# A change to a kernel

A Trainium2 kernel in Tile for eight cores. Each change is traced through the code before it is run; then its result is given, and at the end why.

## The inputs

From the reference program:

~~~python
D_MODEL = 2048
BATCH = 1
SEQ = 512
DEPTH = 1
GRID_W = 64
CTX_LEN = 256
MIX_WIDTH = D_MODEL
HG_WIDTH = MIX_WIDTH // 2
DA_WIDTH = MIX_WIDTH - HG_WIDTH
HG_EXPAND = 128
HG_HEADS = HG_WIDTH // HG_EXPAND
HG_CHUNK = 64
DA_HEAD_DIM = 64
DA_V_DIM = 2 * DA_HEAD_DIM
DA_HEADS = DA_WIDTH // DA_V_DIM
Q_BLOCK = 128
ROPE_BASE = 10000.0
PEER_HEADS = 8
PEER_NKEYS = 128
PEER_EXPERTS = PEER_NKEYS * PEER_NKEYS
PEER_QDIM = 256
PEER_TOPK = 16
PEER_BLOCK = 128
RMS_EPS = 1e-6
IN_WIDTHS = (HG_WIDTH,) * 5 + (DA_WIDTH,) * 3
IN_COLS = sum(IN_WIDTHS)
IN_SPLITS = tuple(int(s) for s in np.cumsum(IN_WIDTHS)[:-1])
kernel_name = 'hybrid_hgrn2_diffattn_peer_block'
F32 = jnp.float32
_drawn_inputs = setup_float32
def setup_float32(seed: int = 0) -> dict:
    key = jax.random.key(0)
    ks = jax.random.split(key, 22)
    L = DEPTH
    def nrm(k, shape, s):
        return jax.random.normal(k, shape, jnp.float32) * s
    return {
        'x': nrm(ks[0], (BATCH, SEQ, D_MODEL), 1.0),
        'c': nrm(ks[1], (BATCH, D_MODEL), 1.0),
        'ctx': nrm(ks[2], (BATCH, CTX_LEN, D_MODEL), 1.0),
        'c_ctx': nrm(ks[3], (D_MODEL,), 1.0),
        'w_ada': nrm(ks[4], (L, D_MODEL, 6 * D_MODEL), 0.5 * D_MODEL ** -0.5),
        'b_ada': nrm(ks[5], (L, 6 * D_MODEL), 0.01),
        'norm1_g': 1.0 + nrm(ks[6], (L, D_MODEL), 0.1),
        'w_in': nrm(ks[7], (L, D_MODEL, IN_COLS), D_MODEL ** -0.5),
        'hg_gamma': nrm(ks[8], (L + 1, 2, HG_WIDTH), 0.5),
        'hg_norm_g': 1.0 + nrm(ks[9], (L, HG_WIDTH), 0.1),
        'da_lambda_q1': nrm(ks[10], (L, DA_HEAD_DIM), 0.1),
        'da_lambda_k1': nrm(ks[11], (L, DA_HEAD_DIM), 0.1),
        'da_lambda_q2': nrm(ks[12], (L, DA_HEAD_DIM), 0.1),
        'da_lambda_k2': nrm(ks[13], (L, DA_HEAD_DIM), 0.1),
        'da_subln_g': 1.0 + nrm(ks[14], (L, DA_WIDTH), 0.1),
        'w_out': nrm(ks[15], (L, MIX_WIDTH, D_MODEL), MIX_WIDTH ** -0.5),
        'norm2_g': 1.0 + nrm(ks[16], (L, D_MODEL), 0.1),
        'peer_w_query': nrm(ks[17], (L, D_MODEL, PEER_HEADS * PEER_QDIM), D_MODEL ** -0.5),
        'peer_sub_keys': nrm(ks[18], (L, PEER_HEADS, 2, PEER_NKEYS, PEER_QDIM // 2), (PEER_QDIM // 2) ** -0.5),
        'peer_u': nrm(ks[19], (L, PEER_EXPERTS, D_MODEL), D_MODEL ** -0.5),
        'peer_v': nrm(ks[20], (L, PEER_EXPERTS, D_MODEL), 0.5),
        'final_norm_g': 1.0 + nrm(ks[21], (D_MODEL,), 0.1),
    }
def setup_float32(seed=0):
    import zlib
    import numpy as np
    out = dict(_drawn_inputs(seed))
    spreads = {}
    factors = {'b_ada': 3.645,
     'hg_gamma': 6.391,
     'hg_norm_g': 3.222,
     'da_lambda_q1': 8.0,
     'da_lambda_q2': 3.856,
     'da_subln_g': 2.776}
    for name, (base, spread) in spreads.items():
        noise = np.random.default_rng([zlib.crc32(name.encode()), seed]).standard_normal(out[name].shape)
        drawn = base * np.exp(spread * noise) if base else spread * noise
        out[name] = __import__('jax').numpy.asarray(drawn.astype(out[name].dtype))
    for name, factor in factors.items():
        out[name] = (out[name] * factor).astype(out[name].dtype)
    return out
def setup_inputs():
    return {k: jnp.asarray(v).astype(jnp.bfloat16) for k, v in setup_float32(0).items()}
~~~

## The kernel

This version passes the check below.

~~~python
import math
import ml_dtypes
import numpy as np
import concourse.bass as bass
from concourse import mybir
BF = mybir.dt.bfloat16
F32 = mybir.dt.float32
U32 = mybir.dt.uint32
U8 = mybir.dt.uint8
ACT = mybir.ActivationFunctionType
OP = mybir.AluOpType
AX = mybir.AxisListType
CORES = ("core_a", "core_b", "hbm")
GROUPS = [list(range(8))]
EPS = 1e-6
LAM_INIT = 0.8 - 0.6 * math.exp(0.0)
def input_shard_spec():
    return {
        "w_out": (None, None, CORES),
        "peer_w_query": (None, None, CORES),
        "peer_sub_keys": (None, CORES, None, None, None),
        "peer_u": (None, CORES, None),
        "peer_v": (None, CORES, None),
    }
def _bf(a):
    return np.ascontiguousarray(a.astype(ml_dtypes.bfloat16))
def _constants():
    row = np.repeat(np.arange(8, dtype=np.float32), 64)
    col = np.tile(np.arange(64, dtype=np.float32), 8)
    inv = (10000.0 ** (-np.arange(16, dtype=np.float32) / 16)).astype(np.float32)
    ang = np.zeros((128, 512), np.float32)
    for p in range(128):
        q = p % 64
        ang[p] = (row if q < 32 else col) * inv[q % 16]
    rot = np.zeros((128, 128), np.float32)
    for m in range(128):
        if m % 32 < 16:
            rot[m + 16, m] = -1.0
        else:
            rot[m - 16, m] = 1.0
    s = np.arange(128)[:, None]
    t = np.arange(128)[None, :]
    fwd = [
        (s < 64) & (t >= 64),
        (s // 64 == t // 64) & (s % 64 < 32) & (t % 64 >= 32),
        (s // 32 == t // 32) & (s % 32 < 16) & (t % 32 >= 16),
        (s // 16 == t // 16) & (s <= t),
    ]
    masks = np.zeros((128, 2, 4, 128), np.uint8)
    for lv in range(4):
        masks[:, 0, lv] = fwd[lv]
        masks[:, 1, lv] = fwd[lv].T
    blk = (np.arange(128)[:, None] // 8 == np.arange(128)[None, :] // 8).astype(np.float32) / 2048
    return dict(
        cos=_bf(np.cos(ang)), sin=_bf(np.sin(ang)), rot=_bf(rot), eye=_bf(np.eye(128)),
        masks=masks, blk=blk,
    )
def kernel(tc, ins, outs):
    nc = tc.nc
    pid = nc.partition_id()
    cst = _constants()
    nc.scalar.preload_act_table_set("natural_log_exp_and_others")
    def const(name):
        return nc.inline_tensor(cst[name], name="k_" + name)
    pools = []
    def open_pool(cm):
        p = cm.__enter__()
        pools.append(cm)
        return p
    def close_pool():
        pools.pop().__exit__(None, None, None)
    ps = open_pool(tc.psum_pool(name="ps", bufs=1))
    base = open_pool(tc.sbuf_pool(name="base", bufs=1))
    BUFS = {"tr": 2, "pj": 2, "ms": 4}
    def bank(tag, shape, dt=F32, name=None):
        return ps.tile(shape, dt, name=name or tag, tag=tag, bufs=BUFS[tag])
    ld = nc.sync.dma_start
    ld2 = nc.scalar.dma_start
    V, S, G = nc.vector, nc.scalar, nc.gpsimd
    mm = nc.tensor.matmul
    order = tc.manual_schedule(engines={mybir.EngineType.PE, mybir.EngineType.SP, mybir.EngineType.Pool})
    order.__enter__()
    vr = base.tile([48, 128], BF, name="vr")
    vr2 = base.tile([20, 128], BF, name="vr2")
    eye = base.tile([128, 128], BF, name="eye")
    ld(out=vr[0:16], in_=ins["c"][0].rearrange("(k p) -> k p", p=128))
    ld(out=vr[16:32], in_=ins["c_ctx"].rearrange("(k p) -> k p", p=128))
    ld2(out=eye[:], in_=const("eye")[:])
    ld2(out=vr[32:48], in_=ins["norm1_g"][0].rearrange("(k p) -> k p", p=128))
    ld2(
        out=vr2[0:12],
        in_=ins["b_ada"][0].rearrange("(s r t p) -> s r t p", s=6, r=8, t=2)[:, bass.ds(pid, 1)],
    )
    ld2(out=vr2[12:14], in_=ins["norm2_g"][0].rearrange("(r t p) -> r t p", r=8, t=2)[bass.ds(pid, 1)])
    ld2(out=vr2[14:15], in_=ins["hg_norm_g"][0].rearrange("(r p) -> r p", p=128)[bass.ds(pid, 1)])
    ld2(out=vr2[15:16], in_=ins["da_subln_g"][0].rearrange("(r p) -> r p", p=128)[bass.ds(pid, 1)])
    ld2(
        out=vr2[16:20],
        in_=ins["hg_gamma"].rearrange("l d (r p) -> (l d) r p", p=128)[:, bass.ds(pid, 1)],
    )
    eps = base.tile([128, 1], F32, name="eps")
    V.memset(eps[:], EPS)
    mhalf = base.tile([128, 1], F32, name="mhalf")
    V.memset(mhalf[:], -0.5)
    ones = base.tile([128, 128], BF, name="ones")
    V.memset(ones[:], 1.0)
    mean128 = base.tile([128, 128], BF, name="mean128")
    V.memset(mean128[:], 1.0 / 128)
    mean8 = base.tile([8, 128], F32, name="mean8")
    V.memset(mean8[:], 1.0 / 2048)
    def rsqrt(out, in_):
        S.activation(out=out, in_=in_, func=ACT.Ln, bias=eps[0 : out.shape[0]])
        S.activation(out=out, in_=out, func=ACT.Exp, scale=-0.5)
    def sigmoid(e):
        S.activation(out=e, in_=e, func=ACT.Ln, bias=1.0)
        S.activation(out=e, in_=e, func=ACT.Exp, scale=-1.0)
    wv = ins["w_ada"][0].rearrange("(k p) (s r c) -> p k s r c", p=128, s=6, r=8)
    wi = ins["w_in"][0].rearrange("(k p) (s r c) -> p k s r c", p=128, s=8, r=8)
    uv = ins["peer_u"][0].rearrange("(e p) d -> p e d", p=128)
    vv = ins["peer_v"][0].rearrange("(e p) d -> p e d", p=128)
    adac = base.tile([128, 6, 2, 2], F32, name="adac")
    def w8(name):
        return base.tile([128, 16, 256], BF, name=name, tag="w8", bufs=2)
    def us_tile(shape, name):
        return base.tile(shape, BF, name=name, tag="us", bufs=3)
    def uv_tile(shape, name):
        return base.tile(shape, BF, name=name, tag="uv", bufs=16)
    def ada_load(seg):
        ws = []
        for h in range(2):
            w = uv_tile([128, 8, 256], "wada")
            ld(out=w[:].unsqueeze(2), in_=wv[:, h * 8 : h * 8 + 8, seg, bass.ds(pid, 1), :])
            ws.append(w)
        return ws
    wload_ins = []
    def wload(s):
        w = uv_tile([128, 16, 128], "wi")
        wload_ins.append(ld(out=w[:].unsqueeze(2), in_=wi[:, :, s, bass.ds(pid, 1), :]))
        return w
    us = {}
    def u_load(e):
        us[e] = us_tile([128, 2048], "us") if e in (5, 6, 7, 15) else uv_tile([128, 2048], "ur")
        ld(out=us[e][:], in_=uv[:, e])
    hT = base.tile([128, 16, 768], BF, name="hT", tag="hT")
    C = open_pool(tc.sbuf_pool(name="C", bufs=1))
    msk = C.tile([128, 2, 4, 128], U8, name="msk")
    rot = C.tile([128, 128], BF, name="rot")
    cosT = C.tile([128, 512], BF, name="cosT")
    sinT = C.tile([128, 512], BF, name="sinT")
    lamv = C.tile([128, 4, 64], BF, name="lamv")
    rst = C.tile([128, 768], BF, name="rst")
    G.memset(rst[:], 1.0)
    G.memset(rst[:].rearrange("p (i t) -> p i t", t=128)[:, :, 0:1], 0.0)
    nrm = open_pool(tc.sbuf_pool(name="nrm", bufs=1))
    xo = nrm.tile([96, 2048], BF, name="xo")
    ld(out=xo[0:64], in_=ins["x"][0, bass.ds(pid * 64, 64)])
    ld(out=xo[64:96], in_=ins["ctx"][0, bass.ds(pid * 32, 32)])
    wa0 = ada_load(0)
    wa1 = ada_load(1)
    wq = wload(0)
    vps = bank("ms", [128, 48], BF)
    nc.tensor.transpose(vps[:], vr[:], eye[0:48, 0:48])
    vps2 = bank("ms", [128, 20], BF)
    nc.tensor.transpose(vps2[:], vr2[:], eye[0:20, 0:20])
    vc = base.tile([128, 48], F32, name="vc")
    V.tensor_copy(out=vc[:], in_=vps[:])
    sg = base.tile([128, 32], F32, name="sg")
    S.activation(out=sg[:], in_=vc[:, 0:32], func=ACT.Exp, scale=-1.0)
    sigmoid(sg[:])
    cact = base.tile([128, 16, 2], BF, name="cact")
    V.tensor_tensor(
        out=cact[:].rearrange("p k j -> p j k"),
        in0=vc[:, 0:32].rearrange("p (j k) -> p j k", j=2),
        in1=sg[:].rearrange("p (j k) -> p j k", j=2),
        op=OP.mult,
    )
    vc2 = base.tile([128, 20], F32, name="vc2")
    V.tensor_copy(out=vc2[:], in_=vps2[:])
    b_ada = vc2[:, 0:12]
    n2g = vc2[:, 12:14]
    hgn = vc2[:, 14:15]
    lbt = base.tile([128, 2], F32, name="lbt")
    V.tensor_tensor(out=lbt[:], in0=vc2[:, 16:18], in1=vc2[:, 18:20], op=OP.subtract)
    S.activation(out=lbt[:], in_=lbt[:], func=ACT.Exp, scale=-1.0)
    sigmoid(lbt[:])
    lb = lbt[:]
    def ada(seg, w):
        acc = bank("ms", [128, 2, 2])
        for t in range(2):
            for k in range(16):
                mm(acc[:, t], lhsT=w[k // 8][:, k % 8, t * 128 : t * 128 + 128], rhs=cact[:, k], start=k == 0, stop=k == 15)
        V.tensor_tensor(
            out=adac[:, seg],
            in0=acc[:],
            in1=b_ada[:, seg * 2 : seg * 2 + 2].unsqueeze(2).to_broadcast([128, 2, 2]),
            op=OP.add,
        )
    ss = nrm.tile([96, 3], F32, name="ss")
    junk = nrm.tile([96, 1280], BF, name="junk")
    S.activation(out=junk[:], in_=xo[:, 0:1280], func=ACT.Square, scale=2048 ** -0.5, accum_out=ss[:, 0:1])
    junk2 = nrm.tile([96, 768], BF, name="junk2")
    V.scalar_tensor_tensor(
        out=junk2[:], in0=xo[:, 1280:], scalar=1.0 / 2048, in1=xo[:, 1280:], op0=OP.mult, op1=OP.mult,
        accum_out=ss[:, 1:2],
    )
    V.tensor_tensor(out=ss[:, 2:3], in0=ss[:, 0:1], in1=ss[:, 1:2], op=OP.add)
    rs = nrm.tile([96, 1], F32, name="rs")
    rsqrt(rs[:], ss[:, 2:3])
    xn = nrm.tile([96, 2048], BF, name="xn")
    V.tensor_scalar_mul(out=xn[:], in0=xo[:], scalar1=rs[:])
    sl = nrm.tile([128, 2, 8, 64], BF, name="sl")
    sc_ = nrm.tile([128, 16, 32], BF, name="sc_")
    xtp = [bank("tr", [128, 8, 96], BF) for _ in range(2)]
    for h in range(2):
        for k in range(8):
            d = (h * 8 + k) * 128
            nc.tensor.transpose(xtp[h][:, k], xn[:, d : d + 128], eye[0:96, 0:96])
        (V.tensor_copy, S.copy)[h](out=sl[:, h], in_=xtp[h][:, :, 0:64])
    ada(0, wa0)
    ada(1, wa1)
    adaall = base.tile([128, 8, 8], F32, name="adaall")
    asend = base.tile([128, 8], F32, name="asend")
    V.tensor_copy(out=asend[:], in_=adac[:, 0:2].rearrange("p s t j -> p (s t j)"))
    rl = nrm.tile([128, 2, 8, 8, 64], BF, name="rl")
    rc = nrm.tile([128, 8, 16, 32], BF, name="rc")
    with tc.collective(replica_groups=GROUPS, shared_outs=[adaall[:], rl[:, 0], rl[:, 1]], sems=3) as cc:
        n0 = cc.remote_dma_broadcast_einops(adaall[:], asend[:], remote_sem=cc.sems[0], repeat="R p c -> S p R c")
        n1 = [
            cc.remote_dma_broadcast_einops(
                rl[:, h].rearrange("p r k t -> p r (k t)"), sl[:, h].rearrange("p k t -> p (k t)"),
                remote_sem=cc.sems[1 + h], repeat="R p c -> S p R c",
            )
            for h in range(2)
        ]
        cc.wait_inc(cc.sems[0], n0, acquire=[adaall[:]])
        for h in range(2):
            cc.wait_inc(cc.sems[1 + h], n1[h], acquire=[rl[:, h]])
    wps = bank("pj", [128, 128])
    for _ in range(64):
        mm(wps[:], lhsT=eye[:], rhs=eye[:], start=True, stop=True)
    av = adaall[:].rearrange("p r (s t j) -> p s j r t", s=2, t=2)
    sh1 = base.tile([128, 2, 16], F32, name="sh1")
    m1 = base.tile([128, 2, 16], F32, name="m1")
    for j in range(2):
        V.tensor_copy(out=sh1[:, j].rearrange("p (r t) -> p r t", t=2), in_=av[:, 0, j])
        got = V.scalar_tensor_tensor(
            out=m1[:, j].rearrange("p (r t) -> p r t", t=2),
            in0=av[:, 1, j],
            scalar=1.0,
            in1=vc[:, 32:48].rearrange("p (r t) -> p r t", t=2),
            op0=OP.add,
            op1=OP.mult,
        )
    wzf = wload(1)
    def after(ins_, first):
        tc.add_manual_dep(
            ins_.ins, first.ins.name, mybir.DependencyInfo(mybir.DependencyClass.Sync, mybir.DependencyReason.DATA),
            reason="leave the DMA rings free for the exchange",
        )
    after(wload_ins[-1], got)
    def modulate(k, j):
        lo, hi = ((256, 768), (0, 256))[j]
        src = rc[:, :, k] if j else rl[:, k // 8, :, k % 8]
        out = hT[:, k, lo:hi].rearrange("p (r t) -> p r t", r=8)
        if k % 2:
            op = S.activation(
                out=out, in_=src, func=ACT.Identity, scale=m1[:, j, k : k + 1], bias=sh1[:, j, k : k + 1]
            )
        else:
            op = V.tensor_scalar(
                out=out, in0=src, scalar1=m1[:, j, k : k + 1], scalar2=sh1[:, j, k : k + 1], op0=OP.mult, op1=OP.add
            )
        return op
    for h in range(2):
        after(S.copy(out=sc_[:, h * 8 : h * 8 + 8], in_=xtp[h][:, :, 64:96]), got)
    for k in range(16):
        mod = modulate(k, 0)
    with tc.collective(replica_groups=GROUPS, shared_outs=[rc[:]], sems=1) as cc:
        n = cc.remote_dma_broadcast_einops(
            rc[:].rearrange("p r k t -> p r (k t)"), sc_[:].rearrange("p k t -> p (k t)"),
            remote_sem=cc.sems[0], repeat="R p c -> S p R c",
        )
        cc.wait_inc(cc.sems[0], n, acquire=[rc[:]])
    wzb = wload(2)
    after(wload_ins[-1], mod)
    wdk = wload(6)
    ld(out=rot[:], in_=const("rot")[:])
    ld(out=cosT[:], in_=const("cos")[:])
    ld(out=sinT[:], in_=const("sin")[:])
    wdq = wload(5)
    ld(out=msk[:], in_=const("masks")[:])
    for i, n in enumerate(("da_lambda_q1", "da_lambda_k1", "da_lambda_q2", "da_lambda_k2")):
        ld(out=lamv[:, i], in_=ins[n][0:1, :].to_broadcast([128, 64]))
    wi_, wv_, wg = [wload(i) for i in (3, 7, 4)]
    q_lat = bank("pj", [128, 512])
    for k in range(16):
        mm(q_lat[:], lhsT=wq[:, k], rhs=hT[:, k, 256:768], start=k == 0, stop=k == 15)
    for k in range(16):
        modulate(k, 1)
    zf_lat, zf_cx = bank("pj", [128, 512]), bank("ms", [128, 256])
    for k in range(16):
        mm(zf_lat[:], lhsT=wzf[:, k], rhs=hT[:, k, 256:768], start=k == 0, stop=k == 15)
    for k in range(16):
        mm(zf_cx[:], lhsT=wzf[:, k], rhs=hT[:, k, 0:256], start=k == 0, stop=k == 15)
    close_pool()
    def proj(w, ctx, mid=None):
        lat = bank("pj", [128, 512])
        cx = bank("ms", [128, 256]) if ctx else None
        for k in range(16):
            if mid is not None and k == 8:
                mid()
            mm(lat[:], lhsT=w[:, k], rhs=hT[:, k, 256:768], start=k == 0, stop=k == 15)
            if ctx:
                mm(cx[:], lhsT=w[:, k], rhs=hT[:, k, 0:256], start=k == 0, stop=k == 15)
        return lat, cx
    H = open_pool(tc.sbuf_pool(name="H", bufs=1))
    def f512(name):
        return H.tile([128, 512], F32, name=name, tag="f512", bufs=4)
    def f768(name):
        return H.tile([128, 768], F32, name=name, tag="f768", bufs=3)
    xc = us_tile([128, 4, 256], "xc")
    ld(
        out=xc[:].unsqueeze(2),
        in_=ins["x"][0].rearrange("(t p) (r c) -> p t r c", p=128, r=8)[:, :, bass.ds(pid, 1), :],
    )
    wo = w8("wo")
    ld(out=wo[:], in_=ins["w_out"][0].rearrange("(k p) c -> p k c", p=128))
    wa2, wa3, wa4, wa5 = [ada_load(seg) for seg in range(2, 6)]
    skr = base.tile([128, 2, 128], BF, name="skr")
    ld(out=skr[:], in_=ins["peer_sub_keys"][0, 0].rearrange("j n d -> n j d"))
    wqy = w8("wqy")
    ld(out=wqy[:], in_=ins["peer_w_query"][0].rearrange("(k p) c -> p k c", p=128))
    for e in range(15):
        u_load(e)
    blk = base.tile([128, 128], F32, name="blk")
    ld(out=blk[:], in_=const("blk")[:])
    fng = base.tile([128, 256], BF, name="fng")
    for j in range(16):
        ld(out=fng[j * 8 : j * 8 + 8], in_=ins["final_norm_g"].rearrange("(p d) -> p d", p=8))
    u_load(15)
    oml = base.tile([128, 2], F32, name="oml")
    V.tensor_scalar(out=oml[:], in0=lb, scalar1=-1.0, scalar2=1.0, op0=OP.mult, op1=OP.add)
    noml = base.tile([128, 2], F32, name="noml")
    V.tensor_scalar(out=noml[:], in0=lb, scalar1=1.0, scalar2=-1.0, op0=OP.mult, op1=OP.add)
    sbn = base.tile([128, 1], F32, name="sbn")
    V.tensor_scalar_mul(out=sbn[:], in0=vc2[:, 15:16], scalar1=1.0 - LAM_INIT)
    def silu(lat, out, scale=None):
        e = f512("sil")
        S.activation(out=e[:], in_=lat[:], func=ACT.Exp, scale=-1.0)
        sigmoid(e[:])
        if scale is None:
            V.tensor_tensor(out=out, in0=lat[:], in1=e[:], op=OP.mult)
        else:
            V.scalar_tensor_tensor(out=out, in0=lat[:], scalar=scale, in1=e[:], op0=OP.mult, op1=OP.mult)
    class Dir:
        pass
    def hg_prep(d, lat, cx):
        D = Dir()
        D.d = d
        D.fw = fw = d == 0
        s_ = f768("sig")
        S.activation(out=s_[:, 256:768], in_=lat[:], func=ACT.Exp, scale=-1.0)
        S.activation(out=s_[:, 0:256], in_=cx[:], func=ACT.Exp, scale=-1.0)
        sigmoid(s_[:])
        D.kk = H.tile([128, 768], BF, name="kk", bufs=2)
        V.tensor_scalar(
            out=D.kk[:], in0=s_[:], scalar1=noml[:, d : d + 1], scalar2=oml[:, d : d + 1], op0=OP.mult, op1=OP.add
        )
        S.activation(out=s_[:], in_=s_[:], func=ACT.Ln, scale=oml[:, d : d + 1], bias=lb[:, d : d + 1])
        D.cum = cum = f768("cum")
        if fw:
            V.tensor_tensor_scan(out=cum[:], data0=rst[:], data1=s_[:], initial=0.0, op0=OP.mult, op1=OP.add)
        else:
            V.tensor_tensor_scan(
                out=cum[:, ::-1], data0=rst[:], data1=s_[:, ::-1], initial=0.0, op0=OP.mult, op1=OP.add
            )
        return D
    def hg_states_prep(D, first=None):
        c3 = D.cum[:].rearrange("p (i t) -> p i t", t=128)
        tot = c3[:, :, 127] if D.fw else c3[:, :, 0]
        D.etot = H.tile([128, 6], F32, name="etot", bufs=2)
        et = S.activation(out=D.etot[:], in_=tot, func=ACT.Exp)
        dk2 = f768("dk2")
        dk = G.tensor_tensor(
            out=dk2[:].rearrange("p (i t) -> p i t", t=128), in0=tot.unsqueeze(2).to_broadcast([128, 6, 128]),
            in1=c3, op=OP.subtract,
        )
        if first is not None:
            after(et, first)
            after(dk, first)
        ek2 = H.tile([128, 768], BF, name="ek2", bufs=2)
        S.activation(out=ek2[:], in_=dk2[:], func=ACT.Exp)
        D.k2 = H.tile([128, 768], BF, name="k2", bufs=2)
        G.tensor_tensor(out=D.k2[:], in0=D.kk[:], in1=ek2[:], op=OP.mult)
        e0 = H.tile([128, 512], BF, name="e0", bufs=2)
        S.activation(out=e0[:], in_=D.cum[:, 256:768], func=ACT.Exp)
        D.q0 = H.tile([128, 512], BF, name="q0", bufs=2)
        G.tensor_tensor(out=D.q0[:], in0=qh[:], in1=e0[:], op=OP.mult)
    def hg_level(D, lv):
        fw = D.fw
        if lv == 0:
            D.lev = {}
            D.sc = H.tile([128, 4, 128], BF, name="sc", bufs=2)
            G.memset(D.sc[:], 0.0)
        half = (64, 32, 16, 8)[lv]
        nb = 512 // (2 * half)
        cb = D.cum[:, 256:768].rearrange("p (b t) -> p b t", b=nb)
        ref = cb[:, :, half - 1 : half] if fw else cb[:, :, half : half + 1]
        refh = ref.to_broadcast([128, nb, half])
        dt_ = f512("df")
        df = dt_[:].rearrange("p (b t) -> p b t", b=nb)
        eq = H.tile([128, 512], BF, name="eq", bufs=3)
        if lv < 3:
            lo, hi = cb[:, :, 0:half], cb[:, :, half:]
            G.tensor_tensor(out=df[:, :, 0:half], in0=refh if fw else lo, in1=lo if fw else refh, op=OP.subtract)
            G.tensor_tensor(out=df[:, :, half:], in0=hi if fw else refh, in1=refh if fw else hi, op=OP.subtract)
            S.activation(out=eq[:], in_=dt_[:], func=ACT.Exp)
            ek = eq
            tsl = slice(half, 2 * half) if fw else slice(0, half)
        else:
            V.tensor_tensor(out=df, in0=cb, in1=ref.to_broadcast([128, nb, 2 * half]), op=OP.subtract)
            V.tensor_scalar(out=dt_[:], in0=dt_[:], scalar1=80.0, scalar2=-80.0, op0=OP.min, op1=OP.max)
            S.activation(out=eq[:], in_=dt_[:], func=ACT.Exp)
            ek = H.tile([128, 512], BF, name="exk")
            S.activation(out=ek[:], in_=dt_[:], func=ACT.Exp, scale=-1.0)
            tsl = slice(0, 2 * half)
        w = tsl.stop - tsl.start
        kl = H.tile([128, 512], BF, name="kl", bufs=4)
        V.tensor_tensor(out=kl[:], in0=D.kk[:, 256:768], in1=ek[:], op=OP.mult)
        ql = H.tile([128, nb, w], BF, name="ql%d" % (lv // 3), bufs=3 - 2 * (lv // 3))
        V.tensor_tensor(
            out=ql[:], in0=qh[:].rearrange("p (b t) -> p b t", b=nb)[:, :, tsl],
            in1=eq[:].rearrange("p (b t) -> p b t", b=nb)[:, :, tsl], op=OP.mult,
        )
        D.lev[lv] = nb // 4, w, tsl, kl, ql
    def hg_score(D, lv):
        nbt, w, tsl, kl, ql = D.lev[lv]
        sp = bank("ms", [128, 4, nbt * w])
        for i in range(4):
            mm(
                sp[:, i], lhsT=kl[:, i * 128 : i * 128 + 128],
                rhs=ql[:, i * nbt : (i + 1) * nbt].rearrange("p b t -> p (b t)"), start=True, stop=True,
            )
        def v4(ap):
            return ap.rearrange("p i (b t) -> p i b t", b=nbt)
        V.copy_predicated(
            out=v4(D.sc[:])[:, :, :, tsl],
            mask=msk[:, D.d, lv].rearrange("p (b t) -> p b t", b=nbt)[:, :, tsl].unsqueeze(1).to_broadcast([128, 4, nbt, w]),
            data=v4(sp[:]),
        )
    def k2_transpose(D):
        D.order = [0, 1, 2, 3, 4] if D.fw else [1, 0, 5, 4, 3]
        k2p = bank("tr", [128, 5, 128], BF)
        for n, i in enumerate(D.order):
            nc.tensor.transpose(k2p[:, n], D.k2[:, i * 128 : i * 128 + 128], eye[:])
        D.k2T = H.tile([128, 5, 128], BF, name="k2T", bufs=2)
        S.copy(out=D.k2T[:], in_=k2p[:])
    def hg_states(D):
        D.st = []
        ups = [bank("ms", [128, 4, 128]), bank("ms", [128, 1, 128])]
        for n, i in enumerate(D.order):
            mm(ups[n // 4][:, n % 4], lhsT=D.k2T[:, n], rhs=iv[:, i, 0], start=True, stop=True)
        prev = None
        for n, i in enumerate(D.order):
            up = ups[n // 4][:, n % 4]
            cur = H.tile([128, 128], F32, name="st%d" % D.d, bufs=2)
            if prev is None:
                V.tensor_copy(out=cur[:], in_=up)
            else:
                V.scalar_tensor_tensor(
                    out=cur[:], in0=prev[:], scalar=D.etot[:, i : i + 1], in1=up, op0=OP.mult, op1=OP.add
                )
            prev = cur
            if n >= 1:
                sb = H.tile([128, 128], BF, name="sb%d%d" % (D.d, n))
                G.tensor_copy(out=sb[:], in_=cur[:])
                D.st.append(sb)
    kT = H.tile([128, 768], BF, name="kT")
    qT = H.tile([128, 512], BF, name="qT")
    def rope_in(lat):
        raw = H.tile([128, 512], BF, name="rraw", bufs=2)
        return raw, S.copy(out=raw[:], in_=lat[:])
    def rope(raw, out):
        rp = bank("ms", [128, 512])
        mm(rp[:], lhsT=rot[:], rhs=raw[:], start=True, stop=True)
        t1 = f512("rt1")
        V.tensor_tensor(out=t1[:], in0=rp[:], in1=sinT[:], op=OP.mult)
        t2 = f512("rt2")
        G.tensor_tensor(out=t2[:], in0=raw[:], in1=cosT[:], op=OP.mult)
        V.tensor_tensor(out=out, in0=t1[:], in1=t2[:], op=OP.add)
    prs = {}
    def da_score(t, m):
        sp = [bank("ms", [128, 512]), bank("ms", [128, 256])]
        lq = qT[m * 64 : m * 64 + 64, t * 128 : t * 128 + 128]
        mm(sp[0][:], lhsT=lq, rhs=kT[m * 64 : m * 64 + 64, 0:512], start=True, stop=True)
        mm(sp[1][:], lhsT=lq, rhs=kT[m * 64 : m * 64 + 64, 512:768], start=True, stop=True)
        mx = H.tile([128, 2], F32, name="mx", bufs=4)
        V.reduce_max(out=mx[:, 0:1], in_=sp[0][:], axis=AX.X)
        V.reduce_max(out=mx[:, 1:2], in_=sp[1][:], axis=AX.X)
        nb_ = H.tile([128, 1], F32, name="nb", bufs=4)
        V.tensor_scalar(
            out=nb_[:], in0=mx[:, 0:1], scalar1=mx[:, 1:2], scalar2=-0.125, op0=OP.max, op1=OP.mult
        )
        p_ = H.tile([128, 768], BF, name="p", tag="p", bufs=4)
        z_ = H.tile([128, 2], F32, name="z", bufs=4)
        S.activation(out=p_[:, 0:512], in_=sp[0][:], func=ACT.Exp, scale=0.125, bias=nb_[:], accum_out=z_[:, 0:1])
        last_exp = S.activation(out=p_[:, 512:768], in_=sp[1][:], func=ACT.Exp, scale=0.125, bias=nb_[:], accum_out=z_[:, 1:2])
        rz = H.tile([128, 1], F32, name="rz", bufs=4)
        V.tensor_tensor(out=rz[:], in0=z_[:, 0:1], in1=z_[:, 1:2], op=OP.add)
        V.reciprocal(out=rz[:], in_=rz[:])
        prs[t, m] = p_, rz
        if m == 1:
            p0, r0 = prs[t, 0]
            G.tensor_scalar(out=p_[:], in0=p_[:], scalar1=rz[:], scalar2=lam[:], op0=OP.mult, op1=OP.mult)
            V.scalar_tensor_tensor(out=p0[:], in0=p0[:], scalar=r0[:], in1=p_[:], op0=OP.mult, op1=OP.subtract)
        return last_exp
    pTs = {}
    def da_transpose(t):
        pd = prs[t, 0][0]
        tp = bank("tr", [128, 6, 128], BF)
        for j in range(6):
            nc.tensor.transpose(tp[:, j], pd[:, j * 128 : j * 128 + 128], eye[:])
        pTs[t] = H.tile([128, 6, 128], BF, name="pT", bufs=4)
        S.copy(out=pTs[t][:], in_=tp[:])
    iv = H.tile([128, 6, 2, 128], BF, name="iv")
    def iv_proj(t, mid=None):
        pv = bank("pj", [128, 2, 128])
        for a, w in enumerate((wi_, wv_)):
            if a == 1 and mid is not None:
                mid()
            for k in range(16):
                mm(pv[:, a], lhsT=hT[:, k, t * 128 : t * 128 + 128], rhs=w[:, k], start=k == 0, stop=k == 15)
        S.copy(out=iv[:, t], in_=pv[:])
    uT = {}
    def u_transpose(e, engines=(S.copy, V.tensor_copy)):
        ut = uT[e] = uv_tile([128, 16, 128], "ut")
        for h in range(2):
            tp = bank("tr", [128, 8, 128], BF)
            for k in range(8):
                nc.tensor.transpose(tp[:, k], us[e][:, (h * 8 + k) * 128 : (h * 8 + k + 1) * 128], eye[:])
            engines[h](out=ut[:, h * 8 : h * 8 + 8], in_=tp[:])
    qh = H.tile([128, 512], BF, name="qh")
    silu(q_lat, qh[:])
    D0 = hg_prep(0, zf_lat, zf_cx)
    for lv in range(4):
        hg_level(D0, lv)
    lat, cx = proj(wzb, True)
    D1 = hg_prep(1, lat, cx)
    lat, cx = proj(wdk, True)
    raw_k, _ = rope_in(lat)
    S.copy(out=kT[:, 0:256], in_=cx[:])
    lat, _ = proj(wdq, False, lambda: rope(raw_k, kT[:, 256:768]))
    raw_q, rawq_copy = rope_in(lat)
    for lv in range(4):
        hg_score(D0, lv)
    rope(raw_q, qT[:])
    for lv in range(4):
        hg_level(D1, lv)
    iv_proj(0)
    iv_proj(1)
    hg_states_prep(D0)
    lj = H.tile([128, 2, 64], F32, name="lj")
    ls = H.tile([128, 2], F32, name="ls")
    after(V.tensor_tensor(out=lj[:], in0=lamv[:, 0::2], in1=lamv[:, 1::2], op=OP.mult), rawq_copy)
    V.reduce_sum(out=ls[:], in_=lj[:], axis=AX.X)
    S.activation(out=ls[:], in_=ls[:], func=ACT.Exp)
    lam = H.tile([128, 1], F32, name="lam")
    V.scalar_tensor_tensor(
        out=lam[:], in0=ls[:, 0:1], scalar=LAM_INIT, in1=ls[:, 1:2], op0=OP.add, op1=OP.subtract
    )
    def g_half(h):
        for k in range(h * 8, h * 8 + 8):
            mm(g_lat[:], lhsT=wg[:, k], rhs=hT[:, k, 256:768], start=k == 0, stop=k == 15)
    gs = H.tile([128, 512], F32, name="gs")
    da_score(0, 0)
    iv_proj(2, lambda: da_score(0, 1))
    g_lat = bank("pj", [128, 512])
    g_half(0)
    da_score(1, 0)
    g_half(1)
    hg_states_prep(D1, da_score(1, 1))
    silu(g_lat, gs[:], hgn)
    iv_proj(3)
    da_transpose(0)
    hg_score(D1, 0)
    da_score(2, 0)
    hg_score(D1, 1)
    iv_proj(4, lambda: da_score(2, 1))
    ada(2, wa2)
    da_transpose(1)
    da_score(3, 0)
    hg_score(D1, 2)
    iv_proj(5, lambda: da_score(3, 1))
    hg_score(D1, 3)
    ada(3, wa3)
    da_transpose(2)
    xcT = base.tile([128, 2, 512], BF, name="xcT")
    tp = bank("tr", [128, 2, 512], BF)
    for a in range(2):
        for t in range(4):
            nc.tensor.transpose(tp[:, a, t * 128 : t * 128 + 128], xc[:, t, a * 128 : a * 128 + 128], eye[:])
    S.copy(out=xcT[:], in_=tp[:])
    k2_transpose(D0)
    k2_transpose(D1)
    ada(4, wa4)
    hg_states(D0)
    hg_states(D1)
    da_transpose(3)
    ap_ = bank("pj", [128, 512])
    for t in range(4):
        for j in range(6):
            mm(ap_[:, t * 128 : t * 128 + 128], lhsT=iv[:, j, 1], rhs=pTs[t][:, j], start=j == 0, stop=j == 5)
    mix = base.tile([128, 2, 512], BF, name="mix")
    hold = base.tile([128, 12288], BF, name="hold", tag="hT")
    big = hold[:, 0:8192].rearrange("p (a r c) -> p a r c", a=2, r=8)
    ior = hold[:, 8192:10240].rearrange("p (i t) -> p i t", t=16)
    def head_sq(o):
        sq = H.tile([128, 512], BF, name="osq", bufs=2)
        S.activation(out=sq[:], in_=o, func=ACT.Square)
        return sq
    def head_rms(sq):
        mp = bank("ms", [128, 512])
        mm(mp[:], lhsT=mean128[:], rhs=sq[:], start=True, stop=True)
        r = f512("orr")
        rsqrt(r[:], mp[:])
        return r
    def gather_mix(a):
        with tc.collective(replica_groups=GROUPS, shared_outs=[big[:, a]], sems=1) as cc:
            n = cc.remote_dma_broadcast_einops(
                big[:, a], mix[:, a], remote_sem=cc.sems[0], repeat="R p c -> S p R c"
            )
            cc.wait_inc(cc.sems[0], n, acquire=[big[:, a]])
    sq = head_sq(ap_[:])
    op_ = bank("pj", [128, 4, 128])
    for z in range(4):
        n = 0
        for D in (D0, D1):
            j = z if D.fw else 3 - z
            mm(op_[:, z], lhsT=iv[:, z + 2, 0], rhs=D.sc[:, z], start=n == 0, stop=False)
            mm(op_[:, z], lhsT=D.st[j][:], rhs=D.q0[:, z * 128 : z * 128 + 128], start=False, stop=n == 1)
            n += 1
    of = op_[:].rearrange("p i t -> p (i t)")
    r = head_rms(sq)
    ada(5, wa5)
    sq = head_sq(of)
    V.scalar_tensor_tensor(out=mix[:, 1], in0=ap_[:], scalar=sbn[:], in1=r[:], op0=OP.mult, op1=OP.mult)
    gather_mix(1)
    u_transpose(0)
    r = head_rms(sq)
    V.tensor_tensor(out=gs[:], in0=of, in1=gs[:], op=OP.mult)
    mixed = V.tensor_tensor(out=mix[:, 0], in0=gs[:], in1=r[:], op=OP.mult)
    gather_mix(0)
    u_transpose(1)
    u_transpose(2)
    m2 = base.tile([128, 2], F32, name="m2")
    V.scalar_tensor_tensor(out=m2[:], in0=adac[:, 4, :, 0], scalar=1.0, in1=n2g, op0=OP.add, op1=OP.mult)
    close_pool()
    close_pool()
    late = open_pool(tc.sbuf_pool(name="late", bufs=1))
    def b2(shape, dt, name):
        return late.tile(shape, dt, name=name, tag="b2", bufs=3)
    x1T = late.tile([128, 2, 512], F32, name="x1T")
    xps = [bank("pj", [128, 512]) for _ in range(2)]
    def out_proj(h, first):
        for a in range(2):
            for r_ in range(8):
                mm(
                    xps[a][:], lhsT=wo[:, h * 8 + r_, a * 128 : a * 128 + 128], rhs=big[:, h, r_],
                    start=first and r_ == 0, stop=not first and r_ == 7,
                )
    u_transpose(3)
    out_proj(1, True)
    u_transpose(4)
    out_proj(0, False)
    skp = bank("tr", [128, 2, 128], BF)
    for j in range(2):
        nc.tensor.transpose(skp[:, j], skr[:, j], eye[:])
    skT = base.tile([128, 2, 128], BF, name="skT")
    S.copy(out=skT[:], in_=skp[:])
    sq = b2([128, 2, 512], BF, "xsq")
    ssp = bank("ms", [1, 512])
    for a in range(2):
        V.scalar_tensor_tensor(
            out=x1T[:, a], in0=xps[a][:], scalar=adac[:, 2, a, 0:1], in1=xcT[:, a], op0=OP.mult, op1=OP.add
        )
        S.activation(out=sq[:, a], in_=x1T[:, a], func=ACT.Square)
        mm(ssp[:], lhsT=ones[:, 0:1], rhs=sq[:, a], start=a == 0, stop=a == 1)
    ssr = b2([1, 512], F32, "ssr")
    S.copy(out=ssr[:], in_=ssp[:])
    ssa = b2([8, 512], F32, "ssa")
    with tc.collective(replica_groups=GROUPS, shared_outs=[ssa[:]], sems=1) as cc:
        n = cc.remote_dma_broadcast_einops(ssa[:], ssr[:], remote_sem=cc.sems[0], repeat="R p c -> S (R p) c")
        cc.wait_inc(cc.sems[0], n, acquire=[ssa[:]])
    u_transpose(5, (V.tensor_copy, V.tensor_copy))
    rsp = bank("ms", [128, 512])
    mm(rsp[:], lhsT=mean8[:], rhs=ssa[:], start=True, stop=True)
    rx = b2([128, 512], F32, "rx")
    rsqrt(rx[:], rsp[:])
    def xch(shape, name):
        return late.tile(shape, BF, name=name, tag="xch", bufs=3)
    h2 = xch([128, 2, 8, 512], "h2")
    hs = b2([128, 2, 512], BF, "hs")
    for a in range(2):
        hx = b2([128, 512], F32, "hx")
        V.tensor_tensor(out=hx[:], in0=x1T[:, a], in1=rx[:], op=OP.mult)
        V.tensor_scalar(
            out=hs[:, a], in0=hx[:], scalar1=m2[:, a : a + 1], scalar2=adac[:, 3, a, 0:1], op0=OP.mult, op1=OP.add
        )
    u_transpose(6, (S.copy, S.copy))
    with tc.collective(replica_groups=GROUPS, shared_outs=[h2[:, 0], h2[:, 1]], sems=2) as cc:
        for a in range(2):
            n = cc.remote_dma_broadcast_einops(
                h2[:, a], hs[:, a], remote_sem=cc.sems[a], repeat="R p c -> S p R c"
            )
            cc.wait_inc(cc.sems[a], n, acquire=[h2[:, a]])
    for e in range(7, 13):
        u_transpose(e)
    def h2k(k):
        return h2[:, k % 2, k // 2]
    qb = b2([128, 2, 512], BF, "qb")
    qps = [bank("ms", [128, 512]) for _ in range(2)]
    for a in range(2):
        for j in range(2):
            for k in range(a, 16, 2):
                mm(qps[j][:], lhsT=wqy[:, k, j * 128 : j * 128 + 128], rhs=h2k(k), start=k == 0, stop=k == 15)
    for j in range(2):
        S.copy(out=qb[:, j], in_=qps[j][:])
    s_sb = late.tile([128, 4, 2, 128], F32, name="s_sb")
    for g in range(2):
        sp = bank("ms", [128, 2, 2, 128])
        for t2 in range(2):
            t = g * 2 + t2
            for j in range(2):
                mm(sp[:, t2, j], lhsT=qb[:, j, t * 128 : t * 128 + 128], rhs=skT[:, j], start=True, stop=True)
        S.copy(out=s_sb[:, g * 2 : g * 2 + 2], in_=sp[:])
    io16 = late.tile([128, 16], BF, name="io16")
    G.iota(io16[:], pattern=[[1, 16]], base=0, channel_multiplier=0, allow_small_or_imprecise_dtypes=True)
    it = G.iota(ior, pattern=[[1, 128], [0, 16]], base=0, channel_multiplier=0, allow_small_or_imprecise_dtypes=True)
    tc.add_manual_dep(
        it.ins, mixed.ins.name, mybir.DependencyInfo(mybir.DependencyClass.Sync, mybir.DependencyReason.DATA),
        reason="keep the long iota off the path to the exchange",
    )
    sv = late.tile([128, 4, 2, 16], F32, name="sv")
    si = late.tile([128, 4, 2, 16], U32, name="si")
    best = late.tile([128, 4, 16], F32, name="best")
    ci = late.tile([128, 4, 16], U32, name="ci")
    def top16(vals, idx, src, n):
        wk = late.tile([128, n], F32, name="wk%d" % n, bufs=2)
        V.max(out=vals[:, 0:8], in_=src)
        V.match_replace(out=wk[:], in_to_replace=vals[:, 0:8], in_values=src, imm_value=-3.0e38)
        V.max_index(out=idx[:, 0:8], in_max=vals[:, 0:8], in_values=src)
        V.max(out=vals[:, 8:16], in_=wk[:])
        V.max_index(out=idx[:, 8:16], in_max=vals[:, 8:16], in_values=wk[:])
    for t in range(4):
        for j in range(2):
            top16(sv[:, t, j], si[:, t, j], s_sb[:, t, j], 128)
        cand = late.tile([128, 16, 16], F32, name="cand", bufs=2)
        G.tensor_tensor(
            out=cand[:],
            in0=sv[:, t, 0].unsqueeze(2).to_broadcast([128, 16, 16]),
            in1=sv[:, t, 1].unsqueeze(1).to_broadcast([128, 16, 16]),
            op=OP.add,
        )
        top16(best[:, t], ci[:, t], cand[:].rearrange("p a b -> p (a b)"), 256)
    pay = late.tile([128, 4, 3, 16], BF, name="pay")
    sif = late.tile([128, 4, 2, 16], BF, name="sif")
    V.tensor_copy(out=sif[:], in_=si[:])
    cu = late.tile([128, 4, 16], U32, name="cu")
    for j in range(2):
        if j == 0:
            V.tensor_single_scalar(out=cu[:], in_=ci[:], scalar=4, op=OP.logical_shift_right)
        else:
            V.tensor_single_scalar(out=cu[:], in_=ci[:], scalar=15, op=OP.bitwise_and)
        cf = late.tile([128, 64], BF, name="cf", bufs=2)
        V.tensor_copy(out=cf[:], in_=cu[:].rearrange("p t k -> p (t k)"))
        eq = b2([128, 64, 16], BF, "eq")
        V.tensor_tensor(
            out=eq[:], in0=cf[:].unsqueeze(2).to_broadcast([128, 64, 16]),
            in1=io16[:].unsqueeze(1).to_broadcast([128, 64, 16]), op=OP.is_equal,
        )
        for t in range(4):
            V.tensor_tensor(
                out=eq[:, t * 16 : t * 16 + 16], in0=eq[:, t * 16 : t * 16 + 16],
                in1=sif[:, t, j].unsqueeze(1).to_broadcast([128, 16, 16]), op=OP.mult,
            )
        with nc.allow_low_precision("indices below 128 are exact in bf16"):
            V.reduce_sum(out=pay[:, :, j], in_=eq[:].rearrange("p (t k) a -> p t k a", t=4), axis=AX.X)
    gx = late.tile([128, 4, 16], F32, name="gx")
    V.tensor_tensor(out=gx[:], in0=best[:], in1=best[:, :, 0:1].to_broadcast([128, 4, 16]), op=OP.subtract)
    S.activation(out=gx[:], in_=gx[:], func=ACT.Exp)
    gz = late.tile([128, 4], F32, name="gz")
    V.reduce_sum(out=gz[:], in_=gx[:], axis=AX.X)
    V.reciprocal(out=gz[:], in_=gz[:])
    V.tensor_tensor(out=pay[:, :, 2], in0=gx[:], in1=gz[:].unsqueeze(2).to_broadcast([128, 4, 16]), op=OP.mult)
    act = xch([128, 16, 512], "act")
    vt = []
    def up(e):
        apz = bank("pj", [128, 512])
        for k in range(16):
            mm(apz[:], lhsT=uT[e][:, k], rhs=h2k(k), start=k == 0, stop=k == 15)
        S.activation(out=act[:, e], in_=apz[:], func=ACT.Gelu)
        v_ = uv_tile([128, 2048], "vt")
        ld(out=v_[:], in_=vv[:, e])
        vt.append(v_)
    up(0)
    u_transpose(13, (S.copy, S.copy))
    up(1)
    u_transpose(14, (S.copy, S.copy))
    up(2)
    u_transpose(15, (S.copy, S.copy))
    x1s = b2([128, 4, 256], BF, "x1s")
    x1b = b2([128, 2, 512], BF, "x1b")
    G.tensor_copy(out=x1b[:], in_=x1T[:])
    for a in range(2):
        tp = bank("tr", [128, 4, 128], BF)
        for t in range(4):
            nc.tensor.transpose(tp[:, t], x1b[:, a, t * 128 : t * 128 + 128], eye[:])
        S.copy(out=x1s[:, :, a * 128 : a * 128 + 128], in_=tp[:])
    g2b = late.tile([128, 2, 16], BF, name="g2b")
    V.tensor_copy(out=g2b[:], in_=adac[:, 5, :, 0:1].to_broadcast([128, 2, 16]))
    g2s = late.tile([16, 256], F32, name="g2s")
    gpp = bank("ms", [16, 256])
    for a in range(2):
        mm(gpp[:, a * 128 : a * 128 + 128], lhsT=g2b[:, a], rhs=eye[:], start=True, stop=True)
    V.tensor_copy(out=g2s[:], in_=gpp[:])
    x1o = late.tile([128, 4, 256], BF, name="x1o")
    g2o = late.tile([128, 256], F32, name="g2o")
    with tc.collective(replica_groups=GROUPS, shared_outs=[x1o[:], g2o[:]], sems=1) as cc:
        n = cc.remote_dma_broadcast_einops(
            x1o[:], x1s[:], remote_sem=cc.sems[0], rearrange="R (S j) t d -> S (j R) t d"
        )
        n += cc.remote_dma_broadcast_einops(g2o[:], g2s[:], remote_sem=cc.sems[0], repeat="R j d -> S (j R) d")
        cc.wait_inc(cc.sems[0], n, acquire=[x1o[:], g2o[:]])
    for e in range(3, 9):
        up(e)
    payr = late.tile([16, 4, 3, 8, 16], BF, name="payr")
    with tc.collective(replica_groups=GROUPS, shared_outs=[payr[:]], sems=1) as cc:
        n = cc.remote_dma_broadcast_einops(
            payr[:], pay[:], remote_sem=cc.sems[0], rearrange="R (S j) t f k -> S j t f R k"
        )
        cc.wait_inc(cc.sems[0], n, acquire=[payr[:]])
    ptp = bank("ms", [128, 3, 4, 16], BF)
    for f in range(3):
        for t in range(4):
            nc.tensor.transpose(ptp[:, f, t], payr[:, t, f].rearrange("j r k -> j (r k)"), eye[0:16, 0:16])
    pt_ = late.tile([128, 3, 64], BF, name="pt_")
    V.tensor_copy(out=pt_[:], in_=ptp[:].rearrange("p f t j -> p f (t j)"))
    gsd = xch([128, 8, 16, 64], "gsd")
    gview = gsd[:].rearrange("p c i t -> p t (c i)")
    def gates(w):
        o1 = base.tile([128, 128, 16], BF, name="o1", tag="w8", bufs=2)
        o2 = base.tile([128, 128, 16], BF, name="o2", tag="w8", bufs=2)
        pv = [pt_[:, f, w * 16 : w * 16 + 16].unsqueeze(1).to_broadcast([128, 128, 16]) for f in range(3)]
        V.tensor_tensor(out=o2[:], in0=pv[1], in1=ior, op=OP.is_equal)
        V.tensor_tensor(out=o1[:], in0=pv[0], in1=ior, op=OP.is_equal)
        V.tensor_tensor(out=o1[:], in0=pv[2], in1=o1[:], op=OP.mult)
        for q in range(4):
            gp = bank("ms", [128, 4, 128])
            for z in range(4):
                mm(gp[:, z], lhsT=o2[:, :, q * 4 + z], rhs=o1[:, :, q * 4 + z], start=True, stop=True)
            t = w * 16 + q * 4
            (V.tensor_copy if q % 2 else S.copy)(out=gview[:, t : t + 4], in_=gp[:])
    for w in range(4):
        up(9 + w)
        gates(w)
    grv = hold[:, 0:8192].rearrange("p (r i t) -> p r i t", r=8, i=16)
    with tc.collective(replica_groups=GROUPS, shared_outs=[grv], sems=1) as cc:
        n = cc.remote_dma_broadcast_einops(grv, gsd[:], remote_sem=cc.sems[0], rearrange="R p S i t -> S p R i t")
        cc.wait_inc(cc.sems[0], n, acquire=[grv])
    for e in range(13, 16):
        up(e)
    for e in range(16):
        V.tensor_tensor(
            out=act[:, e].rearrange("p (t r j) -> p t r j", t=4, r=8),
            in0=act[:, e].rearrange("p (t r j) -> p t r j", t=4, r=8),
            in1=grv[:, :, e].rearrange("p r (t j) -> p t r j", t=4),
            op=OP.mult,
        )
    order.__exit__(None, None, None)
    order = tc.manual_schedule()
    order.__enter__()
    S.preload_act_table_set("natural_log_exp_and_others")
    class Tail:
        pass
    def start(t, pieces):
        T = Tail()
        T.t, T.n, T.lo = t, 0, 0
        T.pieces = pieces
        T.f = late.tile([128, 256], F32, name="f", bufs=2)
        T.fs = late.tile([128, 4], F32, name="fs", bufs=2)
        return T
    def down(T, w, cols, mid, at):
        yb = [bank(tag, [128, 512]) for tag in ("pj", "ms", "pj", "ms")[: len(cols)]]
        for e in range(16):
            if e == at:
                mid()
            for b, rhs in zip(yb, cols):
                mm(b[:], lhsT=act[:, e, T.t * 128 : T.t * 128 + 128], rhs=rhs(e), start=e == 0, stop=e == 15)
        part = us_tile([128, len(cols) * 512], "part")
        for n, b in enumerate(yb):
            (V.tensor_copy if n % 2 else S.copy)(out=part[:, n * 512 : n * 512 + 512], in_=b[:])
        T.red = late.tile([128, w], BF, name="red", tag="red", bufs=2)
        with tc.collective(replica_groups=GROUPS, shared_outs=[T.red[:]], shared_ins=[part[:]], sems=1) as cc:
            k = cc.remote_dma_broadcast_einops(
                T.red[:], part[:], remote_sem=cc.sems[0], reduce="R (S j) (p d) -> S (j p) d", op=OP.add,
                sizes={"p": 8},
            )
            cc.wait_inc(cc.sems[0], k, acquire=[T.red[:]], acquire_for_writing=[part[:]])
    def collect(T):
        w = T.red.shape[1]
        fh = T.f[:, T.lo : T.lo + w]
        V.tensor_tensor(out=fh, in0=T.red[:], in1=g2o[:, T.lo : T.lo + w], op=OP.mult)
        V.tensor_tensor(out=fh, in0=fh, in1=x1o[:, T.t, T.lo : T.lo + w], op=OP.add)
        fj = late.tile([128, 256], BF, name="fj", bufs=2)
        V.scalar_tensor_tensor(
            out=fj[:, 0:w], in0=fh, scalar=1.0, in1=fh, op0=OP.mult, op1=OP.mult, accum_out=T.fs[:, T.n : T.n + 1]
        )
        T.n += 1
        T.lo += w
    def finish(T):
        fp = bank("tr", [128, 1])
        for n in range(T.pieces):
            mm(fp[:], lhsT=blk[:], rhs=T.fs[:, n : n + 1], start=n == 0, stop=n == T.pieces - 1)
        fr = late.tile([128, 1], F32, name="fr", bufs=2)
        rsqrt(fr[:], fp[:])
        fo = late.tile([128, 256], BF, name="fo", bufs=2)
        V.scalar_tensor_tensor(out=fo[:], in0=T.f[:], scalar=fr[:], in1=fng[:], op0=OP.mult, op1=OP.mult)
        fa = us_tile([128, 8, 256], "fa")
        with tc.collective(replica_groups=GROUPS, shared_outs=[fa[:]], sems=1) as cc:
            k = cc.remote_dma_broadcast_einops(fa[:], fo[:], remote_sem=cc.sems[0], repeat="R q d -> S q R d")
            cc.wait_inc(cc.sems[0], k, acquire=[fa[:]])
        ld(
            out=outs[0][0, T.t * 128 : T.t * 128 + 128].rearrange("(r j) (p d) -> (j p) r d", r=8, p=8),
            in_=fa[:],
        )
    def full(e, dc):
        return vt[e][:, dc * 512 : dc * 512 + 512]
    def quarter(e, h, q):
        return vt[e][:].rearrange("p (c h d) -> p c h d", c=8, h=2)[:, q * 4 : q * 4 + 4, h]
    last = None
    def settle():
        if last is not None:
            collect(last)
            finish(last)
    for t in range(3):
        T = start(t, 1)
        down(T, 256, [lambda e, dc=dc: full(e, dc) for dc in range(4)], settle, 8)
        last = T
    T = start(3, 2)
    down(T, 128, [lambda e, q=q: quarter(e, 0, q) for q in range(2)], settle, 14)
    down(T, 128, [lambda e, q=q: quarter(e, 1, q) for q in range(2)], lambda: collect(T), 10)
    collect(T)
    finish(T)
    order.__exit__(None, None, None)
    while pools:
        close_pool()
~~~

## The check

Each version is built for the chip and then run in the instruction-level simulator with its race detector on. The run must end, and the outputs must be finite and agree with the reference within bounds. A version can fail by a data race, a semaphore race, a deadlock, NaN or inf, wrong values, a read of memory that it has not written, or a refusal by the build. The simulator fills memory that was never written with NaN and refuses most reads of bytes that still belong to an earlier tile. Tile gives a tile its slot at its first write; tiles of one tag take their slots in the order in which the code first writes them, while other ready work may be reordered; a deadlock over slots is found when the kernel is built.

## Change 1, to the kernel above

~~~diff
--- before.py
+++ after.py
@@ -433,9 +433,9 @@
             in1=eq[:].rearrange("p (b t) -> p b t", b=nb)[:, :, tsl], op=OP.mult,
         )
         D.lev[lv] = nb // 4, w, tsl, kl, ql
-    def hg_score(D, lv):
+    def hg_score(D, lv, tag="ms"):
         nbt, w, tsl, kl, ql = D.lev[lv]
-        sp = bank("ms", [128, 4, nbt * w])
+        sp = bank(tag, [128, 4, nbt * w])
         for i in range(4):
             mm(
                 sp[:, i], lhsT=kl[:, i * 128 : i * 128 + 128],
@@ -511,7 +511,7 @@
         prs[t, m] = p_, rz
         if m == 1:
             p0, r0 = prs[t, 0]
-            G.tensor_scalar(out=p_[:], in0=p_[:], scalar1=rz[:], scalar2=lam[:], op0=OP.mult, op1=OP.mult)
+            (V if t == 3 else G).tensor_scalar(out=p_[:], in0=p_[:], scalar1=rz[:], scalar2=lam[:], op0=OP.mult, op1=OP.mult)
             V.scalar_tensor_tensor(out=p0[:], in0=p0[:], scalar=r0[:], in1=p_[:], op0=OP.mult, op1=OP.subtract)
         return last_exp
     pTs = {}
@@ -580,31 +580,23 @@
     g_half(1)
     hg_states_prep(D1, da_score(1, 1))
     silu(g_lat, gs[:], hgn)
-    iv_proj(3)
-    da_transpose(0)
-    hg_score(D1, 0)
-    da_score(2, 0)
-    hg_score(D1, 1)
-    iv_proj(4, lambda: da_score(2, 1))
+    iv_proj(3, lambda: (da_transpose(0), da_score(2, 0)))
+    hg_score(D1, 0, "tr")
+    da_score(2, 1)
+    iv_proj(4, lambda: da_transpose(1))
+    da_score(3, 0)
+    hg_score(D1, 1, "tr")
+    iv_proj(5, lambda: da_score(3, 1))
+    hg_score(D1, 2, "tr")
+    hg_score(D1, 3, "tr")
     ada(2, wa2)
-    da_transpose(1)
-    da_score(3, 0)
-    hg_score(D1, 2)
-    iv_proj(5, lambda: da_score(3, 1))
-    hg_score(D1, 3)
-    ada(3, wa3)
     da_transpose(2)
-    xcT = base.tile([128, 2, 512], BF, name="xcT")
-    tp = bank("tr", [128, 2, 512], BF)
-    for a in range(2):
-        for t in range(4):
-            nc.tensor.transpose(tp[:, a, t * 128 : t * 128 + 128], xc[:, t, a * 128 : a * 128 + 128], eye[:])
-    S.copy(out=xcT[:], in_=tp[:])
     k2_transpose(D0)
     k2_transpose(D1)
-    ada(4, wa4)
+    ada(3, wa3)
     hg_states(D0)
     hg_states(D1)
+    ada(4, wa4)
     da_transpose(3)
     ap_ = bank("pj", [128, 512])
     for t in range(4):
@@ -650,6 +642,12 @@
     V.tensor_tensor(out=gs[:], in0=of, in1=gs[:], op=OP.mult)
     mixed = V.tensor_tensor(out=mix[:, 0], in0=gs[:], in1=r[:], op=OP.mult)
     gather_mix(0)
+    xcT = base.tile([128, 2, 512], BF, name="xcT")
+    tp = bank("tr", [128, 2, 512], BF)
+    for a in range(2):
+        for t in range(4):
+            nc.tensor.transpose(tp[:, a, t * 128 : t * 128 + 128], xc[:, t, a * 128 : a * 128 + 128], eye[:])
+    V.tensor_copy(out=xcT[:], in_=tp[:])
     u_transpose(1)
     u_transpose(2)
     m2 = base.tile([128, 2], F32, name="m2")
~~~

### Trace

1. The diff, hunk by hunk.
 - `hg_score` gains `tag="ms"`, so `sp` may sit in another PSUM tag.
 - `da_score`, m == 1: for t == 3 the in-place scale of `p_` goes to V instead of G.
 - The block from `iv_proj(3)` to `da_transpose(3)` is reordered. D1's four scores use `"tr"` (2 banks), `da_transpose(0)` and `(1)` run inside `iv_proj(3)` and `(4)`, and ada(3) and ada(4) move.
 - The `xcT` block (one `"tr"` bank, reads of `xc`, tag `"us"`) leaves this place.
 - The last hunk puts the `xcT` block after `gather_mix(0)`, with V doing the evacuation instead of S.

2. `hg_score` on `"tr"`: does each tile fit one bank? lv 0: half 64, nb 4, nbt 1, w 64, so 4*64*4 = 1024 bytes. lv 1: nb 8, nbt 2, w 32, also 1024. lv 3: nb 32, nbt 8, w 16, so 4*128*4 = 2048 bytes. The other `"tr"` tiles reach 8*128*2 = 2048 bytes. The tag total stays 2+2+4 = 8 banks. Each `mm` has `start=True, stop=True` on its own columns; the Trainium skill's PSUM page says `first_mm` clears bits, not data, so finished neighbours keep their values. The reader is `V.copy_predicated`, and V may read PSUM. Nothing wrong here.

3. `V.tensor_scalar(out=p_[:], in0=p_[:], scalar1=rz[:], scalar2=lam[:])`: the operands are SBUF, both scalars are F32 [128,1], and all start at partition 0. `modulate` has the same two-pointer form with F32 scalars. `rz` is written by `V.reciprocal` just above, and `lam` is written before `da_score(0, 0)`. In-place at identical addresses is not a partial overlap. Legal.

4. `"p"` slots, bufs=4: (0,0), (0,1), (1,0), (1,1) fill them. The last reader of p(0,0) is `da_transpose(0)`. The tuple `(da_transpose(0), da_score(2, 0))` puts that transpose first on PE. p(0,1) is last read by V's subtract, and so is p(1,1). p(1,0) is read by `da_transpose(1)` inside `iv_proj(4)`, before `da_score(3, 0)`. No read is placed behind its own waiter.

5. `"pj"`: iv2, `g_lat`, iv3, iv4, iv5, `ap_`. iv4 takes `g_lat`'s slot after `silu(g_lat, ...)`, which needs only S and V. In `iv_proj(3)` the a=0 group has its stop at k=15 before `mid()`, so mid's matmuls on other banks disturb nothing. `hg_states` reads `iv[:, i, 0]` up to i=5, after `iv_proj(5)`. Sound.

6. `"tr"` in the reordered region: transpose(0), score 0, transpose(1), scores 1, 2, 3, transpose(2), k2 D0, k2 D1, transpose(3). Each is evacuated by S or V with inputs that come earlier on PE or Pool. For instance, score 0's evacuation needs D1's `sc`, cleared by Pool in `hg_level(D1, 0)`. No cycle here. `hg_states` D0 plus D1 use four `"ms"` banks, and ada(4) takes a fifth once V has read D0's. That also closes.

7. The moved `xcT` block: who waits for `xc`? `xc` is the first `"us"` tile, and `us_tile` has `bufs=3`. `u_load` uses `us_tile` for e in (5, 6, 7, 15). So `"us"` is xc, us5, us6, which fills three slots, then us7. us5 and us6 are read by `u_transpose(5)` and `u_transpose(6)`, much later. Hence the DMA of `u_load(7)` can start only when `xc` is released, and the only readers of `xc` are the transposes in the `xcT` block. Formerly these followed `da_transpose(2)`; now they follow `gather_mix(0)`.

8. What stands behind `u_load(7)`? `tc.manual_schedule` covers PE, SP and Pool, so SP issues in code order. After u7 come u8..u14, `blk`, `fng`, u15. While u7 waits, none of those is issued. u8..u14 are `uv_tile`s.

9. Does anything ahead of the `xcT` transposes on PE need those? Counting `"uv"` (bufs=16): wa0 1-2, wa1 3-4, wq 5, wzf 6, wzb 7, wdk 8, wdq 9, `wi_`, `wv_`, `wg` 10-12, wa2 to wa5 13-20, u0..u4 21-25, u8..u14 26-32. `ut` of `u_transpose(0)` is number 33. Tiles of one tag are first written in code order, so `ut(0)` cannot get its first write before u8..u14 have theirs. Its weights are no obstacle: number 17 (wa4) is released by ada(4). The ordering behind u8..u14 is the point.

10. PE order at the end of the stage: `gather_mix(1)`, `u_transpose(0)`, `head_rms(sq)`, `gather_mix(0)`, then the `xcT` transposes. `u_transpose(0)` takes both `"tr"` banks, h=0 and h=1. Each is freed only by `engines[h](out=ut[:, h * 8 : h * 8 + 8], in_=tp[:])`, and both writes need the slot of `ut(0)`. The `xcT` block's `bank("tr", [128, 2, 512], BF)` is the next `"tr"` tile and needs one of those two banks back.

11. Closing the loop:
 - `xcT`'s transposes wait for a `"tr"` bank.
 - The bank waits for the copy into `ut(0)`.
 - `ut(0)` waits for the first writes of u8..u14.
 - u8 waits on SP behind u7.
 - u7 waits for the slot of `xc`.
 - `xc` waits for `xcT`'s transposes.

 Could S or V reordering break it? No: every link is a slot, a tag order or the fixed order of PE or SP. Could `us[0]` be late instead? u0 is loaded before u5, so `u_transpose(0)` does reach PE and does take the banks. In the passing order the `xc` transposes came before `u_transpose(0)` on PE, with `"tr"` evacuated without any `"uv"` slot, so u7 went ahead.

12. Remaining places: `xcT` is still written before `x1T` reads it after `out_proj`. `V.tensor_copy` from PSUM BF to SBUF is legal. `base` is still open there. ada(2) to ada(4) keep their weights loaded before u0, and `adac[:, 4]` is written before `m2`. No further fault.

13. Weighing: legality, bank sizes, `"p"` reuse and the score order all hold. The cycle of step 11 involves no timing and is met on every schedule, with slots resolved when the kernel is built. The forecast is a deadlock over slots, through `"us"`, `"uv"` and `"tr"`, caused by moving the release of `xc` behind `u_transpose(0)`.

Verdict before the run: it deadlocks (chance of passing: 4 in 100).

### Result

The version deadlocked.

~~~text
concourse.bass_interp.DeadlockException: Deadlock detected!
Tile us_519 (needed by I-520, InstDMACopy from kernel.py::143) is waiting for a slot of tag 'us' (without tag= or offset=, a tile's tag is its name) of pool 'base' (bufs=3); all of that tag's slots are held by us_515, us_517, xc_481.
Tile tr_1546 (needed by I-1547, InstMatmult from kernel.py::649) is waiting for a slot of tag 'tr' (without tag= or offset=, a tile's tag is its name) of pool 'ps' (bufs=2); all of that tag's slots are held by tr_1514, tr_1524.
If the tiles on a line above must be live at the same time, raise bufs= for their tag or give some of them another tag.
Core 0, ins I-522, InstDMACopy from kernel.py::143 deadlocked waiting for instruction I-520, InstDMACopy from kernel.py::143 to start in instruction I-522
Core 0, ins I-524, InstDMACopy from kernel.py::143 deadlocked waiting for instruction I-522, InstDMACopy from kernel.py::143 to start in instruction I-524
Core 0, ins I-536, InstDMACopy from kernel.py::336 deadlocked waiting for instruction I-534, InstDMACopy from kernel.py::143 to start in instruction I-536
Core 0, ins I-538, InstDMACopy from kernel.py::339 deadlocked waiting for instruction I-536, InstDMACopy from kernel.py::336 to start in instruction I-538
Core 0, ins I-539, InstDMACopy from kernel.py::339 deadlocked waiting for instruction I-538, InstDMACopy from kernels/tile_own_a
~~~

## Trying a fix

Step 11 found it: us_519 (I-520) is u7, blocked by xc_481; I-522 and I-524 are u8 and u9 behind it; tr_1546 (I-1547, line 649) is the xcT transpose tile; tr_1514 and tr_1524 are u_transpose(0)'s. The xcT transposes must come first on PE.

~~~diff
--- before.py
+++ after.py
@@ -638,5 +638,4 @@
     V.scalar_tensor_tensor(out=mix[:, 1], in0=ap_[:], scalar=sbn[:], in1=r[:], op0=OP.mult, op1=OP.mult)
     gather_mix(1)
-    u_transpose(0)
     r = head_rms(sq)
     V.tensor_tensor(out=gs[:], in0=of, in1=gs[:], op=OP.mult)
@@ -649,4 +648,5 @@
             nc.tensor.transpose(tp[:, a, t * 128 : t * 128 + 128], xc[:, t, a * 128 : a * 128 + 128], eye[:])
     V.tensor_copy(out=xcT[:], in_=tp[:])
+    u_transpose(0)
     u_transpose(1)
     u_transpose(2)
~~~

The xcT transposes need only xc, eye and a "tr" bank from the k2 or da_transpose evacuations, none of which waits for u7. Their end frees xc, so u7 and then u8 to u14 issue before ut(0), number 33 of "uv", is needed; ada(4) and ada(5) have freed weights by then. No tile or byte is added. The remaining risk is a fault in the reordered scores that the deadlock hid. Chance of passing: 90 in 100.

The patched version passed the check.

The pass confirms that the slots close with `u_transpose(0)` behind the `xcT` block, and the reordered scores pass with it; no hunk was tested alone, nor was the patched version run on a chip. It cures the fault for the check and keeps every line of the change, giving up `u_transpose(0)` between `gather_mix(1)` and `head_rms(sq)`. The block could also stand just before `u_transpose(0)`. "must come first on PE" is too strong: a tag of its own for `xc`, given space, would open the ring too.

## Why change 1 failed

The case is decided by the check's rule that tiles of one tag are first written in code order, together with the order that `tc.manual_schedule` fixes on PE and SP. Before the change the `xcT` block followed `da_transpose(2)` and stood ahead of `u_transpose(0)`; the `tr` banks before it were evacuated into `pT` tiles, outside `uv`, so `xc` was released without any write to a `ut` tile.

On a chip. The build stops while the instructions are being ordered, so no program exists and nothing reaches a chip.

The trace in hindsight. The forecast was right, by the real cause. Steps 7 to 11 decided it: the three `us` slots, SP's fixed order, `ut(0)` as `uv` tile 33, and `u_transpose(0)` holding both `tr` banks.

The message names the two slot waits and part of the SP queue. It does not name the `uv` link, which rests on the recount: 12 tiles to `wg`, 20 to `wa5`, 25 to `u4`, 32 to `u14`.

No second fault was named, and none showed once the ring was open. The failing build had stopped before the simulator could test anything of steps 2 to 6. The patched version keeps the `tr` scores, the new order and the scaling of `p_` on V for t == 3, so its pass bears those steps out as a whole, though no hunk by itself. Step 12 holds there too: `xcT` is written by `V.tensor_copy` after `gather_mix(0)` and before `x1T` reads it.

To carry over. When the last reader of a tile is moved later on a fixed-order engine, find which load waits for that tile's slot, what queues behind that load, and whether anything now ahead of the moved reader needs that load or those later ones to go first.
